# A change to a kernel

A Trainium2 kernel in raw Bass. Each change is traced through the code before it is run; then its result is given, and at the end why.

## The inputs

From the reference program:

~~~python
D_MODEL = 1024
BATCH = 1
SEQ = 256
DEPTH = 1
DEC_BATCH = 1
DEC_SEQ = 1024
PAST_LEN = 128
D_MIX = D_MODEL
CONV_W = D_MIX // 2
CONV_K = 3
N_HEADS = 4
V_DIM = (D_MIX // 2) // N_HEADS
QK_DIM = V_DIM // 2
QK_W = N_HEADS * QK_DIM
V_W = N_HEADS * V_DIM
N_GATES = 4
CHUNK = 128
N_EXPERTS = 16
EXPERT_FF = 1024
CAPACITY_FACTOR = 2
EPS = 1e-6
SPLITS = (CONV_W, 2 * CONV_W, 3 * CONV_W,
          3 * CONV_W + QK_W, 3 * CONV_W + 2 * QK_W,
          3 * CONV_W + 2 * QK_W + V_W, 3 * CONV_W + 2 * QK_W + 2 * V_W)
D_IN = 3 * CONV_W + 2 * QK_W + 2 * V_W + N_GATES * N_HEADS
kernel_name = "hybrid_conv_mlstm_ec_moe_encoder"
_drawn_inputs = setup_inputs
def setup_inputs(seed: int = 0) -> dict:
    key = jax.random.key(seed)
    ks = jax.random.split(key, 16)
    f32 = jnp.float32
    x_prompt = jax.random.normal(ks[0], (BATCH, SEQ, D_MODEL), f32)
    x_sample = jax.random.normal(ks[1], (DEC_BATCH, DEC_SEQ, D_MODEL), f32)
    norm1_g = 1.0 + 0.05 * jax.random.normal(ks[2], (DEPTH, D_MODEL), f32)
    w_in = jax.random.normal(ks[3], (DEPTH, D_MODEL, D_IN), f32) * D_MODEL ** -0.5
    conv_w = jax.random.normal(ks[4], (DEPTH, CONV_K, CONV_W), f32) * CONV_K ** -0.5
    i_bias = 0.1 * jax.random.normal(ks[5], (DEPTH, 2, N_HEADS), f32)
    f_bias = jnp.linspace(3.0, 6.0, N_HEADS, dtype=f32)[None, None, :] + \
        0.1 * jax.random.normal(ks[6], (DEPTH, 2, N_HEADS), f32)
    gate_bias = jnp.stack([i_bias[:, 0], f_bias[:, 0], i_bias[:, 1], f_bias[:, 1]], axis=1)
    head_norm_g = 1.0 + 0.05 * jax.random.normal(ks[7], (DEPTH, V_W), f32)
    w_out = jax.random.normal(ks[8], (DEPTH, D_MIX, D_MODEL), f32) * D_MIX ** -0.5
    norm2_g = 1.0 + 0.05 * jax.random.normal(ks[9], (DEPTH, D_MODEL), f32)
    w_router = jax.random.normal(ks[10], (DEPTH, D_MODEL, N_EXPERTS), f32) * D_MODEL ** -0.5
    w_gate = jax.random.normal(ks[11], (DEPTH, N_EXPERTS, D_MODEL, EXPERT_FF), f32) * D_MODEL ** -0.5
    w_up = jax.random.normal(ks[12], (DEPTH, N_EXPERTS, D_MODEL, EXPERT_FF), f32) * D_MODEL ** -0.5
    w_down = jax.random.normal(ks[13], (DEPTH, N_EXPERTS, EXPERT_FF, D_MODEL), f32) * EXPERT_FF ** -0.5
    final_g = 1.0 + 0.05 * jax.random.normal(ks[14], (D_MODEL,), f32)
    return {"x_prompt": x_prompt, "x_sample": x_sample, "norm1_g": norm1_g, "w_in": w_in,
            "conv_w": conv_w, "gate_bias": gate_bias, "head_norm_g": head_norm_g, "w_out": w_out,
            "norm2_g": norm2_g, "w_router": w_router, "w_gate": w_gate, "w_up": w_up,
            "w_down": w_down, "final_g": final_g}
def setup_inputs(seed=0):
    import zlib
    import numpy as np
    out = dict(_drawn_inputs(seed))
    spreads = {}
    factors = {'head_norm_g': 2.889, 'norm2_g': 3.206}
    for name, (base, spread) in spreads.items():
        noise = np.random.default_rng([zlib.crc32(name.encode()), seed]).standard_normal(out[name].shape)
        drawn = base * np.exp(spread * noise) if base else spread * noise
        out[name] = __import__('jax').numpy.asarray(drawn.astype(out[name].dtype))
    for name, factor in factors.items():
        out[name] = (out[name] * factor).astype(out[name].dtype)
    return out
~~~

## The kernel

This version passes the check below. Parts that the changes do not touch are left out, as marked.

~~~python
from contextlib import ExitStack
import concourse.bass as bass
from concourse import mybir
ALU = mybir.AluOpType
ACT = mybir.ActivationFunctionType
AX_X = mybir.AxisListType.X
F32 = mybir.dt.float32
F32R = mybir.dt.float32r
BF16 = mybir.dt.bfloat16
U32 = mybir.dt.uint32
P = 128
NEG = -1.0e30
# ... lines 13 to 19 left out
def hybrid_conv_mlstm_moe(nc, x_prompt, x_sample, norm1_g, w_in, conv_w, gate_bias, head_norm_g, w_out,
                          norm2_g, w_router, w_gate, w_up, w_down, final_g, y_prompt, y_sample):
    D = x_prompt.shape[2]
    SP_, SS_ = x_prompt.shape[1], x_sample.shape[1]
    T = SP_ + SS_
    KD = D // P
    NT = T // P
    NTP = SP_ // P
# ... lines 28 to 33 left out
    NE = w_gate.shape[1]
    FF = w_gate.shape[3]
    KF = FF // P
    CAPP, CAPS = 2 * SP_ // NE, 2 * SS_ // NE
    NC = CAPP + CAPS
# ... lines 39 to 46 left out
    y_chunk = [y_prompt[0, t * P:(t + 1) * P, :] for t in range(NTP)] + \
# ... lines 48 to 56 left out
    acc_d = nc.dram_tensor("acc_d", (T, D), F32).ap()
    tok_d = nc.dram_tensor("tok_d", (T, D), F32).ap()
    groups = [(0, SP_)] + [(SP_ + i * 512, 512) for i in range(SS_ // 512)]
    BATCHES = [(0, 2), (2, 6), (6, NT)]
# ... lines 61 to 64 left out
    CH = 256
# ... lines 66 to 71 left out
    for j, (kind, _, part) in enumerate(chunks):
# ... lines 73 to 86 left out
    staged = [i for i, g in enumerate(pgroups) if g[1] in ("k", "q", "v", "o", "gb")]
    stage_no = {i: s for s, i in enumerate(staged)}
    of_chunk = {j: [i for i, g in enumerate(pgroups) if g[0] == j] for j in range(-1, NCH)}
# ... lines 90 to 93 left out
    with out:
        def sem(name):
            return out.enter_context(nc.semaphore(name))
        def keep(name, shape, dt=F32):
            return out.enter_context(nc.sbuf_tensor(name, shape, dt))
        psum = out.enter_context(nc.psum_tensor("psum", [P, 8, 512], F32))
        ident = keep("ident", [P, P])
        colS = keep("colS", [P, 36, 40])
        zrow = keep("zrow", [ROWS, 1])
        aff = keep("aff", [P, NT, NE])
        logit_max = keep("logit_max", [P, NT, 4])
        HALF2, PROMPT = 32, 64
        SEL = PROMPT + NE
        AFF = keep("AFF", [SEL, SS_ // 2])
        GV = keep("GV", [SEL, P])
        GI = keep("GI", [SEL, P], U32)
        GIF = keep("GIF", [SEL, P])
        GV2 = keep("GV2", [NE, P])
        GI2 = keep("GI2", [NE, P])
# ... lines 113 to 118 stand in the diff
                for n, shape, dt in specs:
                    got[n] = s.enter_context(nc.sbuf_tensor(n, shape, dt))
                for part in inner:
                    with ExitStack() as t:
                        for n, shape, dt in part:
                            got[n] = t.enter_context(nc.sbuf_tensor(n, shape, dt))
            return got
        b = stage_buffers([
            ("hn_hi", [P, KD, T], F32R), ("hn_lo", [P, KD, T], F32R),
            ("wraw", [P, 2, KD, CH], F32), ("whi", [P, 2, KD, CH], F32R), ("wlo", [P, 2, KD, CH], F32R),
            ("stage", [P, NST, 512], F32),
            ("graw", [P, KD, 4 * H], F32), ("gbias", [P, 1], F32), ("cw", [P, 3, CW // P], F32),
            ("wg_hi", [P, KD, P], F32R), ("wg_lo", [P, KD, P], F32R), ("mst", [ROWS, NT], F32),
            ("st1", [P, 3, NT], F32)],
            [("xa", [P, NT, D], F32), ("g1", [P, D], F32), ("sq1", [P, D], F32)],
# ... lines 134 to 138 left out
        d = stage_buffers([
            ("woh", [P, KD, D], F32R), ("wol", [P, KD, D], F32R),
            ("masks", [P, 2, P], F32), ("hgb", [P, VW], F32), ("g2b", [P, D], F32), ("wr", [P, KD, NE], F32),
# ... lines 142 to 146 left out
            ("mix", [P, H, DV], F32), ("mxh", [P, 2, KD, P], F32R), ("mxl", [P, 2, KD, P], F32R),
            ("sm", [P, 2, 16], F32), ("ms", [P, 2, 3, H], F32), ("mt", [P, 2, 3, 1], F32)],
            [("woraw", [P, KD, D], F32)],
            [("xs", [P, 2, D], F32), ("x1", [P, 2, D], F32), ("tk", [P, 2, D], F32), ("tkT", [P, KD, P], F32),
             ("junk", [P, D], F32)])
        RAW, RING = 8, 6
        PIECE = KD * CH
# ... lines 154 to 166 stand in the diff
            "w_in0 w_in1 wg_hi wg_lo w_hi w_lo proj ev_act ev_dve st0 st1 st2 st3 "
            "soft rows_t rows_exp rows_nat rows_out colT_ps "
            "cst_in dcb_in col_done wo_in0 wo_in1 wo_hi wo_lo l1_0 l1_1 kT_ps wk_done u_ps st_upd st_out0 st_out1 "
            "ld0 ld1 ld_mix0 ld_mix1 ld_x0 ld_x1 padded masked qs_done s_ps x_done e_done sd_done num_ps "
            "den_done hb_done ht_done hsum og_done mix_done mixT_ps mxh_done mxl_done o_ps x1_done "
            "x1_out0 x1_out1 sum2 tk_done tk_out0 tk_out1 tkT_ps tkT_done "
# ... lines 173 to 179 stand in the diff
        ld_mix, ld_x = (S["ld_mix0"], S["ld_mix1"]), (S["ld_x0"], S["ld_x1"])
        wo_in, st_out = (S["wo_in0"], S["wo_in1"]), (S["st_out0"], S["st_out1"])
        x1_out, tk_out = (S["x1_out0"], S["x1_out1"]), (S["tk_out0"], S["tk_out1"])
        er = (S["er0"], S["er1"], S["er2"], S["er3"], S["er4"], S["er5"], S["er6"], S["er7"])
        f_in = (S["f_in0"], S["f_in1"], S["f_in2"], S["f_in3"], S["f_in4"])
        def barrier(eng, k):
            eng.drain().then_inc(S["bar"], 1)
            eng.wait_ge(S["bar"], 5 * k)
        def rows_of(row):
            return row.partition_broadcast(P).rearrange("p a n -> p (a n)")
        seqs = [(0, NTP), (NTP, NT)]
        fwd = list(range(NT))
        bwd = [c for lo, hi in seqs for c in range(hi - 1, lo - 1, -1)]
        starts = [lo for lo, _ in seqs]
        def natural(ap2, lo, hi):
            return ap2[:, lo * P:hi * P]
        def reverse(ap2, lo, hi):
            return ap2[:, hi * P - 1:lo * P - 1:-1] if lo else ap2[:, hi * P - 1::-1]
        ORDER = list(range(NTP, NT)) + list(range(NTP))
        NS = NT - NTP
        def tokens_of(n):
            return slice(ORDER[n] * P, (ORDER[n] + 1) * P)
# ... lines 202 to 204 left out
        NB = 12
        TOKEN_BANK, FIRST_BANKS = 7, (7, 6, 5)
        def raw_slot(s, j):
            return (4 * s + j) % RAW
        def raw_loads(s, j):
# ... lines 210 to 219 stand in the diff
            return psum[:, bank, 0:CH].rearrange("p (c j t) -> p c j t", c=2, j=4)
        block = out.enter_context(nc.Block())
        @block.sync
        def _(sp):
            for i, (lo, hi) in enumerate(BATCHES):
                for n in range(lo, hi):
                    sp.dma_start(b["xa"][:, n, :], x_chunk[n]).then_inc(x_in[i], 16)
                if i == 0:
                    sp.dma_start(b["g1"][:, :], rows_of(norm1_g)).then_inc(S["g1_in"], 16)
# ... lines 229 to 239 left out
            def load_state_step(i):
                if i == 0:
# ... lines 242 to 245 left out
                    with nc.allow_non_contiguous_dma(reason="decays by head"):
                        for half in range(2):
                            for dr in range(2):
                                for pr in range(2):
                                    r = 4 * dr + 2 * pr + half
                                    sp.dma_start(b["dcb"][64 * half:64 * half + 64, dr, pr, :],
                                                 decay_d[r:r + 1, :].partition_broadcast(64)
# ... lines 253 to 255 left out
                for dr, c in ((0, fwd[i]), (1, bwd[i])):
                    t = slice(c * P, (c + 1) * P)
# ... lines 258 to 272 left out
            barrier(sp, 1)
            def load_scan(n):
# ... lines 275 to 277 left out
                sp.dma_start(d["negm"][:, s, :, :], negm_d[:, t].partition_broadcast(P)).then_inc(ld[s], 16)
# ... lines 279 to 281 left out
                for half in range(2):
# ... lines 283 to 285 left out
                    sp.dma_start(d["inter"][rows, s, :, :], inter_d.rearrange("(r a) t -> a r t", a=2)[half, :, t]
                                 .partition_broadcast(64)).then_inc(ld[s], 16)
# ... lines 288 to 303 left out
            sp.dma_start(d["hgb"][:, :], rows_of(head_norm_g)).then_inc(S["cst_in"], 16)
            sp.dma_start(d["g2b"][:, :], rows_of(norm2_g)).then_inc(S["cst_in"], 16)
# ... lines 306 to 312 left out
            sp.wait_ge(S["wo_lo"], KD)
# ... lines 314 to 320 left out
            barrier(sp, 2)
            def load_weights(e, s, first=False):
                for j in range(NB):
                    if j >= RAW:
                        sp.wait_ge(S["elo"], NB * e + j - RAW + 1)
                    elif not first and j < 4:
                        sp.wait_ge(S["elo"], NB * e + j - 7)
                    elif not first:
                        sp.wait_ge(S["dn_ps"], 4 * e + j - 7)
                    raw = f["eraw"][:, raw_slot(s, j), :]
                    if j < 8:
                        w, i = (w_gate, w_up)[j % 2], j // 2
                        sp.dma_start(gate_up_tiles(raw), w[0, bass.ds(e, 1), :, i * CH:(i + 1) * CH]
                                     .rearrange("a (k p) n -> p (a k) n", p=P)).then_inc(er[raw_slot(s, j)], 16)
                    else:
                        q = j - 8
                        sp.dma_start(raw.rearrange("p (k n) -> p k n", k=2),
                                     w_down[0, bass.ds(e, 1), 2 * P * q:2 * P * (q + 1), :]
                                     .rearrange("a (k p) n -> p (a k) n", p=P)).then_inc(er[raw_slot(s, j)], 16)
            load_weights(0, 0, first=True)
            with sp.Fori(0, NE // 2 - 1) as g:
# ... lines 342 to 354 stand in the diff
            ch = Chain(pool, S["pool_ch"])
            ch(pool.memset(ident[:, :], 0.0))
            pool.affine_select(out=ident[:, :], in_=ident[:, :], compare_op=ALU.not_equal, fill=1.0, base=0,
                               pattern=[[-1, P]], channel_multiplier=1).then_inc(S["const"], 1)
            pool.memset(b["gbias"][:, :], 0.0).then_inc(S["zeroed"], 1)
            ch(pool.memset(zrow[:, :], 0.0))
# ... lines 361 to 363 left out
            for n in range(NT):
                pool.wait_ge(S["sumsq"], n + 1)
                pool.tensor_tensor(b["xa"][:, n, :], b["xa"][:, n, :], b["g1"][:, :], ALU.mult
# ... lines 367 to 371 left out
            def store_group(i):
                _, kind, part, m, t0, w = pgroups[i]
# ... lines 374 to 378 left out
                elif kind in ("v", "o"):
                    dst = (v_d if kind == "v" else o_d)[m * P:(m + 1) * P, part * CH:(part + 1) * CH]
# ... lines 381 to 383 left out
                if i == of_chunk[1][-1]:
                    pool.wait_ge(S["rows_nat"], 1)
                    pool.wait_ge(S["rows_exp"], 9)
                    with nc.allow_non_contiguous_dma(reason="one decay a chunk"):
                        for dr in range(2):
                            rows, dst = slice(32 * dr, 32 * dr + H), slice(4 * dr, 4 * dr + 4)
                            pool.dma_start(negm_d[dst, :], b["R"][rows, 4, :]).then_inc(S["rows_out"], 16)
                            pool.dma_start(inter_d[dst, :], b["R"][rows, 3, :]).then_inc(S["rows_out"], 16)
                            last = (P - 1, 0)[dr]
# ... lines 393 to 407 left out
            barrier(pool, 1)
            pool.memset(d["qz"][:, :, :, :], 0.0).then_inc(S["padded"], 1)
            ch(pool.memset(d["masks"][:, :, :], 0.0))
            ch(pool.affine_select(out=d["masks"][:, 0, :], in_=d["masks"][:, 0, :], compare_op=ALU.is_ge, fill=NEG,
                                  base=0, pattern=[[1, P]], channel_multiplier=-1))
            pool.affine_select(out=d["masks"][:, 1, :], in_=d["masks"][:, 1, :], compare_op=ALU.is_ge, fill=NEG,
                               base=0, pattern=[[-1, P]], channel_multiplier=1).then_inc(S["masked"], 1)
# ... lines 415 to 430 left out
            for n in range(NT + 1):
                if n + 1 < NT:
                    scale_queries(n + 1)
                if n >= 1:
# ... lines 435 to 437 left out
                    pool.dma_start(acc_d[t, :], d["x1"][:, m % 2, :]).then_inc(x1_out[m % 2], 16)
# ... lines 439 to 443 left out
            barrier(pool, 2)
# ... lines 445 to 447 left out
            acc_quarters = acc_d.rearrange("t (j n) -> (t j) n", j=4)
            def settle():
                pool.sem_inc(S["settled"], 1)
            def gather(e, copied):
                pool.tensor_copy(f["idx"][:, 0, :], IDX[:, bass.ds(e, 1), :].rearrange("p a n -> p (a n)")
                                 ).then_inc(S["idx_cp"], 1)
                pool.wait_ge(S["idx_cp"], copied + 1)
                settle()
                pool.indirect_dma_start(f["xg"][:, :], None, tok_d,
                                        bass.IndirectOffsetOnAxis(ap=f["idx"][:, 0, 0:1], axis=0)
                                        ).then_inc(S["gath"], 16)
                pool.indirect_dma_start(f["xgp"][:, :], None, tok_quarters,
                                        bass.IndirectOffsetOnAxis(ap=f["idx"][:, 0, 1:2], axis=0)
                                        ).then_inc(S["gath"], 16)
            def scatter(e):
                pool.wait_ge(S["y_done"], e + 1)
                settle()
                pool.indirect_dma_start(acc_d, bass.IndirectOffsetOnAxis(ap=f["idx"][:, 1, 0:1], axis=0),
                                        f["yt"][:, :], None, compute_op=ALU.add).then_inc(S["scat"], 16)
                pool.indirect_dma_start(acc_quarters, bass.IndirectOffsetOnAxis(ap=f["idx"][:, 1, 1:2], axis=0),
                                        f["yp"][:, :], None, compute_op=ALU.add).then_inc(S["scat"], 16)
            pool.wait_ge(S["sel_done"], 1)
            settle()
            gather(0, 0)
            def expert(e, first=False, last=False):
                if not last:
                    pool.wait_ge(S["exT_ps"], 3 * e + 3)
                    settle()
                    gather(e + 1, 1 + 3 * e)
                if first:
                    pool.wait_ge(S["sel_done"], 2)
                else:
                    scatter(e - 1)
                    pool.wait_ge(S["scat"], 32 * e)
                settle()
                pool.tensor_copy(f["idx"][:, 1, :], IDX[:, bass.ds(e, 1), :].rearrange("p a n -> p (a n)")
                                 ).then_inc(S["idx_cp"], 1)
                pool.tensor_copy(f["gcol"][:, :], GC[:, bass.ds(e, 1), :].rearrange("p a n -> p (a n)")
                                 ).then_inc(S["idx_cp"], 1)
                pool.wait_ge(S["idx_cp"], 1 + 3 * e + (2 if last else 3))
            expert(0, first=True)
            with pool.Fori(0, NE // 2 - 1) as g:
# ... lines 490 to 498 stand in the diff
            def tokens_high(n):
                act.wait_ge(S["xT_ps"], n + 1)
                act.activation(b["hn_hi"][:, :, n * P:(n + 1) * P], psum[:, 2 * (n % 3):2 * (n % 3) + 2, :]
                               .rearrange("p a (k t) -> p (a k) t", k=4), ACT.Copy).then_inc(S["hn_hi"], 1)
            for lo, hi in BATCHES:
                act.wait_ge(x_in[BATCHES.index((lo, hi))], 16 * (hi - lo))
                for n in range(lo, hi):
                    if n >= 1:
                        act.wait_ge(S["sumsq"], n)
                    act.activation(b["sq1"][:, :], b["xa"][:, n, :], ACT.Square, scale=D ** -0.5,
                                   accum_out=b["st1"][:, 0, n:n + 1]).then_inc(S["sumsq"], 1)
                if lo == 0:
                    for n in range(lo, hi):
                        tokens_high(n)
                elif hi < NT:
                    act.wait_ge(S["small_in"], 16 * 8)
                    act.wait_ge(S["zeroed"], 3)
                    for row, g in ((0, 0), (32, 2), (64, 1), (96, 3)):
                        w = act.activation(b["wg_hi"][:, :, row:row + H], b["graw"][:, :, g * H:(g + 1) * H], ACT.Copy)
                    w.then_inc(S["wg_hi"], 1)
            for n in range(BATCHES[0][1], NT):
                tokens_high(n)
            def split_high(j):
# ... lines 522 to 524 left out
                act.activation(b["whi"][:, j % 2, :, :], b["wraw"][:, j % 2, :, :], ACT.Copy).then_inc(S["w_hi"], 1)
            split_high(0)
            for j in range(-1, NCH):
                if 0 <= j < NCH - 1:
                    split_high(j + 1)
                for i in of_chunk[j]:
                    _, kind, part, m, t0, w = pgroups[i]
# ... lines 532 to 565 left out
                if j == 0:
                    act.wait_ge(S["zeroed"], 4)
                    for k, (q, src, scale) in enumerate(((1, b["GA"], 1.0), (3, b["LI"], 1.0), (2, b["LF"], -1.0))):
                        act.wait_ge(S["rows_t"], k + 1)
                        act.activation(b["R"][0:H, q, :], src[0:H, :], ACT.Exp, scale=scale).then_inc(S["rows_exp"], 1)
                        for lo, hi in seqs:
                            act.activation(reverse(b["R"][32:32 + H, q, :], lo, hi), natural(src[32:32 + H, :], lo, hi),
                                           ACT.Exp, scale=scale).then_inc(S["rows_exp"], 1)
# ... lines 574 to 580 left out
            barrier(act, 1)
# ... lines 582 to 586 left out
            def out_high(h):
                act.wait_ge(wo_in[h], 16)
                for k in range(4 * h, 4 * h + 4):
                    act.activation(d["woh"][:, k, :], d["woraw"][:, k, :], ACT.Copy).then_inc(S["wo_hi"], 1)
            exponentials(0)
            out_high(0)
            for n in range(NT + 2):
                if n < NT:
# ... lines 595 to 606 left out
                    for h in range(H):
                        i = act.activation(d["junkh"][:, h, :], d["ht"][:, h, :], ACT.Square, scale=DV ** -0.5,
                                           accum_out=d["ms"][:, n % 2, 0, h:h + 1])
# ... lines 610 to 615 left out
                    act.activation(d["mxh"][:, n % 2, 0:4, :], d["cvs"][:, n % 2, :, :], ACT.Copy
                                   ).then_inc(S["mxh_done"], 1)
                if n >= 2:
# ... lines 619 to 621 left out
                    act.activation(d["tkT"][:, :, :], psum[:, 1:3, :].rearrange("p a (k t) -> p (a k) t", k=4),
                                   ACT.Copy).then_inc(S["tkT_done"], 1)
                if n >= 2:
                    m = n - 2
                    act.wait_ge(S["lgmax"], m + 1)
                    act.activation(aff[:, m, :], psum[:, 3, 0:NE], ACT.Exp, bias=logit_max[:, m, 0:1],
                                   accum_out=logit_max[:, m, 1:2]).then_inc(S["exps"], 1)
                if 1 <= n <= NT:
# ... lines 630 to 633 left out
                    act.activation(d["junk"][:, :], d["x1"][:, m % 2, :], ACT.Square, scale=D ** -0.5,
                                   accum_out=d["mt"][:, m % 2, 0, :]).then_inc(S["sum2"], 1)
                if n < NT:
                    act.wait_ge(S["mixT_ps"], n + 1)
                    act.activation(d["mxh"][:, n % 2, 4:8, :], psum[:, 5, :].rearrange("p (k t) -> p k t", k=4),
                                   ACT.Copy).then_inc(S["mxh_done"], 1)
            barrier(act, 2)
            def high(e, s, h3, j, first=False):
# ... lines 642 to 644 left out
                elif not first and j < 2:
                    act.wait_ge(S["gu_ps"], 8 * e)
                elif not first:
                    act.wait_ge(S["dn_ps"], 4 * e + j - 5)
                act.activation(f["ehi"][:, j % RING, :], f["eraw"][:, raw_slot(s, j), :], ACT.Copy
# ... lines 650 to 669 stand in the diff
                tokens_high(0, 0, g, FIRST_BANKS[g])
            narrow_tokens(0, 0)
            def expert(e, s, h3, first=False, last=False):
                def ahead(j):
                    if not last:
                        high(e + 1, 1 - s, h3 + 3 * s, j)
                if not first:
                    y_out(e - 1)
                high(e, s, h3, 5, first)
                for p in range(4):
# ... lines 680 to 687 left out
                    act.activation(f["hc"][:, 2 * p:2 * p + 2, 0, :], f["hid"][:, 2 * p:2 * p + 2, 0:CAPS], ACT.Copy
                                   ).then_inc(S["hc_hi"], 1)
                    act.activation(f["hbf"][:, 2 * p:2 * p + 2, :], f["hid"][:, 2 * p:2 * p + 2, 0:CAPS], ACT.Copy
                                   ).then_inc(S["hb_bf"], 1)
                    if p < 3:
                        high(e, s, h3, 2 * p + 7)
                        if not last:
# ... lines 695 to 700 stand in the diff
                    ahead(j)
            expert(0, 0, 0, first=True)
            with act.Fori(0, NE // 2 - 1) as g:
# ... lines 704 to 717 stand in the diff
            def inverse_root(r, v, t):
                ch(dve.tensor_scalar(v, v, EPS, None, ALU.add))
                ch(dve.tensor_scalar(r.bitcast(U32), v.bitcast(U32), -0.5, float(0x5f3759df), ALU.mult, ALU.add))
                c = 1.0
                for _ in range(3):
                    ch(dve.tensor_tensor(t, r, r, ALU.mult))
                    ch(dve.tensor_tensor(t, t, v, ALU.mult))
                    ch(dve.scalar_tensor_tensor(r, t, -3.0 * c * c, r, ALU.add, ALU.mult))
                    c = -2.0 * c ** 3
                ch(dve.tensor_scalar(r, r, 1.0 / c, None, ALU.mult))
            def tokens_low(n):
                dve.wait_ge(S["hn_hi"], n + 1)
                dve.tensor_tensor(b["hn_lo"][:, :, n * P:(n + 1) * P], psum[:, 2 * (n % 3):2 * (n % 3) + 2, :]
                                  .rearrange("p a (k t) -> p (a k) t", k=4),
                                  b["hn_hi"][:, :, n * P:(n + 1) * P].bitcast(F32), ALU.subtract
                                  ).then_inc(S["hn_lo"], 1)
            for lo, hi in BATCHES:
                dve.wait_ge(S["sumsq"], hi)
                inverse_root(b["st1"][:, 1, lo:hi], b["st1"][:, 0, lo:hi], b["st1"][:, 2, lo:hi])
                for n in range(lo, hi):
                    dve.wait_ge(S["xg_done"], n + 1)
                    dve.tensor_scalar(b["xa"][:, n, :], b["xa"][:, n, :], b["st1"][:, 1, n:n + 1], None, ALU.mult
                                      ).then_inc(S["xn_done"], 1)
                if 0 < lo and hi < NT:
                    dve.wait_ge(S["wg_hi"], 1)
                    for row, g in ((0, 0), (32, 2), (64, 1), (96, 3)):
                        w = dve.tensor_tensor(b["wg_lo"][:, :, row:row + H], b["graw"][:, :, g * H:(g + 1) * H],
                                              b["wg_hi"][:, :, row:row + H].bitcast(F32), ALU.subtract)
                    w.then_inc(S["wg_lo"], 1)
                if hi < NT:
                    for n in range(lo, hi):
                        tokens_low(n)
            for n in range(*BATCHES[-1]):
                tokens_low(n)
            def split_low(j):
                dve.wait_ge(S["w_hi"], j + 1)
                dve.tensor_tensor(b["wlo"][:, j % 2, :, :], b["wraw"][:, j % 2, :, :],
                                  b["whi"][:, j % 2, :, :].bitcast(F32), ALU.subtract).then_inc(S["w_lo"], 1)
# ... lines 756 to 759 left out
            def gate_rows():
# ... lines 761 to 787 left out
                dve.tensor_tensor(by_chunk(b["GA"]), by_chunk(b["LI"]), ends, ALU.subtract).then_inc(S["rows_t"], 1)
# ... lines 789 to 799 left out
                dve.tensor_tensor(b["LF"][:, :], b["LF"][:, :], b["MM"][:, :], ALU.add).then_inc(S["rows_t"], 1)
# ... lines 801 to 832 left out
            for j in range(-1, NCH):
# ... lines 834 to 847 left out
                for i in of_chunk[j]:
# ... lines 849 to 852 left out
                    _, kind, part, m, t0, w = pgroups[i]
# ... lines 854 to 878 left out
            barrier(dve, 1)
# ... lines 880 to 891 left out
            def residual(n, h):
# ... lines 893 to 898 left out
                dve.tensor_tensor(d["x1"][:, n % 2, 512 * h:512 * h + 512], psum[:, 6 + h, :],
                                  d["xs"][:, n % 2, 512 * h:512 * h + 512], ALU.add).then_inc(S["x1_done"], 1)
# ... lines 901 to 920 left out
            def out_low(h):
                for k in range(4 * h, 4 * h + 4):
                    dve.wait_ge(S["wo_hi"], k + 1)
                    dve.tensor_tensor(d["wol"][:, k, :], d["woraw"][:, k, :], d["woh"][:, k, :].bitcast(F32),
                                      ALU.subtract).then_inc(S["wo_lo"], 1)
# ... lines 926 to 929 left out
            for n in range(NT + 2):
# ... lines 931 to 988 left out
                if n < NT:
                    dve.wait_ge(S["mxh_done"], 2 * n + 2)
                    dve.tensor_tensor(d["mxl"][:, s, 4:8, :], psum[:, 5, :].rearrange("p (k t) -> p k t", k=4),
                                      d["mxh"][:, s, 4:8, :].bitcast(F32), ALU.subtract).then_inc(S["mxl_done"], 1)
                if 1 <= n <= NT:
# ... lines 994 to 998 left out
                    inverse_root(d["mt"][:, q, 1, :], d["mt"][:, q, 0, :], d["mt"][:, q, 2, :])
# ... lines 1000 to 1002 left out
                    dve.scalar_tensor_tensor(d["tk"][:, q, :], d["x1"][:, q, :], d["mt"][:, q, 1, :], d["g2b"][:, :],
                                             ALU.mult, ALU.mult).then_inc(S["tk_done"], 1)
                if n == NT:
                    choose(both_halves, half, CAPS, 4, 8)
                if n >= 2:
                    m = n - 2
                    dve.wait_ge(S["exps"], m + 1)
                    ch(dve.reciprocal(logit_max[:, m, 2:3], logit_max[:, m, 1:2]))
                    dve.tensor_scalar(aff[:, m, :], aff[:, m, :], logit_max[:, m, 2:3], None, ALU.mult
                                      ).then_inc(S["aff_done"], 1)
            barrier(dve, 2)
            choose(both_halves, half, CAPS, 8, CAPS // 8)
            dve.tensor_copy(GIF[0:NE, :], GI[0:NE, :])
            dve.tensor_copy(GV2[:, :], GV[HALF2:HALF2 + NE, ::-1])
            ch(dve.tensor_scalar(GI2[:, :], GI[HALF2:HALF2 + NE, ::-1], float(half), None, ALU.add))
            dve.tensor_tensor(from_first[:, :], GV[0:NE, :], GV2[:, :], ALU.is_ge)
            ch(dve.tensor_tensor(GIF[0:NE, :], GIF[0:NE, :], GI2[:, :], ALU.subtract))
            ch(dve.tensor_tensor(GV[0:NE, :], GV[0:NE, :], GV2[:, :], ALU.max))
            ch(dve.tensor_tensor(GIF[0:NE, :], GIF[0:NE, :], from_first[:, :], ALU.mult))
            dve.scalar_tensor_tensor(GIF[0:NE, :], GIF[0:NE, :], float(SP_), GI2[:, :], ALU.add, ALU.add
                                     ).then_inc(S["topk"], 1)
            dve.wait_ge(S["affT_ps"], 2)
            ch(dve.tensor_copy(AFF[PROMPT:SEL, 0:SP_], psum[0:NE, 1, 0:SP_]))
            choose(slice(PROMPT, SEL), SP_, CAPP, 0, CAPP // 8)
            dve.tensor_copy(GV[PROMPT:SEL, CAPP:P].rearrange("p (a n) -> p a n", n=CAPP),
                            GV[PROMPT:SEL, 0:CAPP].rearrange("p (a n) -> p a n", a=1).to_broadcast([NE, 3, CAPP]))
            for j in range(4):
                i = dve.tensor_scalar(GIF[PROMPT:SEL, CAPP * j:CAPP * (j + 1)], GI[PROMPT:SEL, 0:CAPP], 4.0, float(j),
                                      ALU.mult, ALU.add)
            i.then_inc(S["topk"], 1)
            def by_expert(t2):
# ... lines 1034 to 1039 stand in the diff
                dve.wait_ge(S["ehi"], NB * e + j + 1)
                dve.tensor_tensor(f["elo"][:, j % RING, :], f["eraw"][:, raw_slot(s, j), :],
# ... lines 1042 to 1049 stand in the diff
                base = 2 * (i % 2)
                both = psum[:, base:base + 2, 0:2 * NC].rearrange("p a (t n) -> p a n t", t=2)
                dve.tensor_reduce(f["gu"][:, (i // 2) % 2, i % 2, :, :], both, AX_X, ALU.add).then_inc(S["gu_add"], 1)
            def hidden(e, p, first):
                dve.wait_ge(S["sg_done"], 4 * e + p + 1)
                if not first:
                    dve.wait_ge(S["dn_ps"], 4 * e + p - 3)
                dve.tensor_tensor(f["hid"][:, 2 * p:2 * p + 2, :], f["sg"][:, :, :], f["gu"][:, p % 2, :, 1, :], ALU.mult
                                  ).then_inc(S["hid_done"], 1)
            def hidden_low(e, p):
                dve.wait_ge(S["hc_hi"], 4 * e + p + 1)
                dve.tensor_tensor(f["hc"][:, 2 * p:2 * p + 2, 1, :], f["hid"][:, 2 * p:2 * p + 2, 0:CAPS],
                                  f["hc"][:, 2 * p:2 * p + 2, 0, :].bitcast(F32), ALU.subtract
# ... lines 1063 to 1069 left out
            def expert(e, s, first=False, last=False):
                for p in range(4):
# ... lines 1072 to 1074 left out
                    else:
                        hidden_low(e, p - 1)
                        low(e, s, 2 * p + 4)
                        if p < 3 and not last:
# ... lines 1079 to 1082 left out
                    if p == 3 and not last:
# ... lines 1084 to 1086 left out
                if not last:
                    for j in range(5):
                        low(e + 1, 1 - s, j)
            expert(0, 0, first=True)
            with dve.Fori(0, NE // 2 - 1) as g:
# ... lines 1092 to 1106 stand in the diff
            def transpose_tokens(n):
                pe.wait_ge(S["xn_done"], n + 1)
                if n >= 3:
                    pe.wait_ge(S["hn_lo"], n - 2)
                for k in range(KD):
# ... lines 1112 to 1136 left out
            for n in range(BATCHES[1][1]):
                transpose_tokens(n)
            for i, (j, kind, part, m, t0, w) in enumerate(pgroups):
# ... lines 1140 to 1186 left out
            barrier(pe, 1)
# ... lines 1188 to 1270 left out
            barrier(pe, 2)
# ... lines 1272 to 1274 left out
            def token_columns(e, g, bank):
# ... lines 1276 to 1282 left out
                tr.then_inc(S["exT_ps"], 1)
            def products(o, j, c, x, xb):
                hi = gate_up_tiles(f["ehi"][:, j % RING, :])
                lo = gate_up_tiles(f["elo"][:, j % RING, :])
                for k in range(KD):
                    pe.matmul(o[:, 0:2 * NC], hi[:, k, c], x[:, k, :, :].rearrange("p a t -> p (a t)"),
                              start=(k == 0), stop=False, skip_group_check=True)
                for k in range(KD):
                    mm = pe.matmul(o[:, NC:2 * NC], lo[:, k, c], xb[:, k, :], start=False, stop=(k == KD - 1),
                                   skip_group_check=True)
                return mm
            def down(e, s, q):
                j = 8 + q
                pe.wait_ge(S["elo"], NB * e + j + 1)
                pe.wait_ge(S["hc_lo"], 4 * e + q + 1)
                pe.wait_ge(S["hb_bf"], 4 * e + q + 1)
                for kk in range(2):
                    k = 2 * q + kk
                    for h in range(2):
                        c = slice(kk * D + 512 * h, kk * D + 512 * h + 512)
# ... lines 1303 to 1305 left out
                        pe.matmul(o, f["hbf"][:, k, :], f["elo"][:, j % RING, c], start=False, stop=(k == KF - 1))
                for kk in range(2):
                    k = 2 * q + kk
                    for i in range(4):
                        c = slice(kk * D + CH * i, kk * D + CH * (i + 1))
                        mm = pe.matmul(psum[CAPP * i:CAPP * (i + 1), 6, 0:CH], f["hid"][:, k, CAPS:NC],
                                       f["eraw"][:, raw_slot(s, j), c], start=(k == 0), stop=(k == KF - 1))
                mm.then_inc(S["dn_ps"], 1)
            for g in range(3):
                token_columns(0, g, FIRST_BANKS[g])
            def expert(e, s, first=False, last=False):
                pe.wait_ge(S["xc_lo"], 3 * e + 3)
                pe.wait_ge(S["xb_done"], e + 1)
                for p in range(4):
                    pe.wait_ge(S["elo"], NB * e + 2 * p + 2)
                    for m in range(2):
                        i = 2 * p + m
# ... lines 1323 to 1329 stand in the diff
                if not first:
                    pe.wait_ge(S["y_done"], e)
                for q in range(4):
                    down(e, s, q)
            expert(0, 0, first=True)
            with pe.Fori(0, NE // 2 - 1) as g:
# ... lines 1336 to 1342 stand in the diff
    import numpy as _np
    import concourse.bacc as _bacc
    from concourse import mybir as _mybir
    from concourse.bass_utils import run_bass_kernel_spmd as _run
    nc = _bacc.Bacc("TRN2", target_bir_lowering=False, num_devices=1)
# ... lines 1348 to 1352 left out
    outs = [("y_prompt", inputs["x_prompt"].shape), ("y_sample", inputs["x_sample"].shape)]
# ... lines 1354 to 1357 left out
    return tuple(r.results[0][f"out_{name}_dram"] for name, _ in outs)
~~~

## The check

Each version is built for the chip and then run in the instruction-level simulator with its race detector on. The run must end, and the outputs must be finite and agree with the reference within bounds. A version can fail by a data race, a semaphore race, a deadlock, NaN or inf, wrong values, a read of memory that it has not written, or a refusal by the build. The simulator fills memory that was never written with NaN and refuses most reads of bytes that still belong to an earlier tile.

## Change 1, to the kernel above

~~~diff
--- before.py
+++ after.py
@@ -113,6 +113,7 @@
         from_first = keep("from_first", [NE, P])
         GC = keep("GC", [P, NE, 2])
         IDX = keep("IDX", [P, NE, 2], U32)
+        last_idx = keep("last_idx", [P, 1], U32)
         def stage_buffers(specs, *inner):
             got = {}
             with ExitStack() as s:
@@ -154,13 +155,26 @@
         f = stage_buffers([
             ("eraw", [P, RAW, PIECE], F32), ("ehi", [P, RING, PIECE], F32R), ("elo", [P, RING, PIECE], BF16),
             ("xg", [P, D], F32), ("xgp", [P, CH], F32),
-            ("xc", [P, 2, KD, 2, NC], F32R), ("xb", [P, 2, KD, NC], BF16),
+            ("xc1", [P, KD, 2, NC], F32R), ("xb", [P, 2, KD, NC], BF16),
             ("gu", [P, 2, 2, 2, NC], F32), ("sg", [P, 2, NC], F32), ("hid", [P, KF, NC], F32),
             ("hc", [P, KF, 2, CAPS], F32R), ("hbf", [P, KF, CAPS], BF16),
             ("yt", [P, D], F32), ("yp", [P, CH], F32),
-            ("idx", [P, 2, 2], U32), ("gcol", [P, 2], F32)])
-        z = stage_buffers([("fx", [P, NT, D], F32), ("fq", [P, D], F32), ("gf", [P, D], F32),
-                           ("fs", [P, 4, NT], F32)])
+            ("idx", [P, 2, 2], U32), ("gcol", [P, 2], F32)],
+            [("xc0", [P, KD, 2, NC], F32R)],
+            [("spare", [P, KD * 2 * NC], F32)])
+        xc = (f["xc0"], f["xc1"])
+        spare = f["spare"]
+        same_token = spare[:, 2 * D:2 * D + P]
+        fs = spare[:, 2 * D + P:2 * D + P + 3 * NT].rearrange("p (a n) -> p a n", a=3)
+        fl = spare[:, 2 * D + 2 * P:2 * D + 2 * P + 8].rearrange("p (a n) -> p a n", a=4)
+        gains = colS[:, :, :].rearrange("p a c -> p (a c)")
+        gf, gfq = gains[:, 0:D], gains[:, D:D + CH]
+        FINAL = [0, 1, 8, 9, 2, 3, 4, 5, 6, 7]
+        FINAL_BATCHES = [(0, 4), (4, NT)]
+        def final_tile(n):
+            if n < 8:
+                return f["eraw"][:, n // 2, D * (n % 2):D * (n % 2) + D]
+            return spare[:, D * (n - 8):D * (n - 8) + D]
         S = {n: sem("s_" + n) for n in (
             "bar act_ch dve_ch pool_ch "
             "x_in0 x_in1 x_in2 g1_in xg_done const zeroed small_in sumsq xn_done xT_ps hn_hi hn_lo "
@@ -173,7 +187,7 @@
             "lg_ps lgmax exps aff_done affT_ps topk selT_ps sel_done "
             "er0 er1 er2 er3 er4 er5 er6 er7 ehi elo idx_cp gath exT_ps xc_hi xc_lo xb_done "
             "gu_ps gu_add sg_done hid_done hc_hi hc_lo hb_bf dn_ps y_done scat settled "
-            "gf_in f_in0 f_in1 f_in2 f_in3 f_in4 f_sum f_y f_out").split()}
+            "gf_in f_in0 f_in1 f_in2 f_in3 f_in4 f_sum f_y f_out f_gath f_same f_row f_sq f_quart f_done f_set").split()}
         x_in = (S["x_in0"], S["x_in1"], S["x_in2"])
         w_ind, stg = (S["w_in0"], S["w_in1"]), (S["st0"], S["st1"], S["st2"], S["st3"])
         l1, ld = (S["l1_0"], S["l1_1"]), (S["ld0"], S["ld1"])
@@ -210,10 +224,10 @@
             return (4 * s + j) // RAW + s
         def gate_up_tiles(t2):
             return t2.rearrange("p (k n) -> p k n", k=KD)
-        def token_slots(xc, g):
+        def token_slots(x, g):
             if g < 2:
-                return xc[:, 4 * g:4 * g + 4, 0:CAPS]
-            return xc[:, :, CAPS:NC].rearrange("p (j c) t -> p c j t", c=2)
+                return x[:, 4 * g:4 * g + 4, 0:CAPS]
+            return x[:, :, CAPS:NC].rearrange("p (j c) t -> p c j t", c=2)
         def token_psum(bank, g):
             if g < 2:
                 return psum[:, bank, :].rearrange("p (k t) -> p k t", k=4)
@@ -342,13 +356,18 @@
                 load_weights(2 * g + 1, 1)
                 load_weights(2 * g + 2, 0)
             load_weights(NE - 1, 1)
-            barrier(sp, 3)
-            sp.dma_start(z["gf"][:, :], rows_of(final_g.rearrange("(a d) -> a d", a=1))).then_inc(S["gf_in"], 16)
-            for n in range(NT):
-                sp.dma_start(z["fx"][:, n, :], acc_d[n * P:(n + 1) * P, :]).then_inc(f_in[n // 2], 16)
-            for n in range(NT):
-                sp.wait_ge(S["f_y"], n + 1)
-                sp.dma_start(y_chunk[n], z["fx"][:, n, :]).then_inc(S["f_out"], 16)
+            sp.dma_start(gf, rows_of(final_g.rearrange("(a d) -> a d", a=1))).then_inc(S["gf_in"], 16)
+            for j in range(4):
+                sp.dma_start(gfq[32 * j:32 * j + 32, :], final_g.rearrange("(a d) -> a d", a=1)[:, CH * j:CH * (j + 1)]
+                             .partition_broadcast(32).rearrange("p a n -> p (a n)")).then_inc(S["gf_in"], 16)
+            sp.wait_ge(S["scat"], 32 * (NE - 1))
+            for k, n in enumerate(FINAL):
+                if n < 8:
+                    sp.wait_ge(S["elo"], NB * (NE - 1) + 4 + n // 2 + 1)
+                sp.dma_start(final_tile(n), acc_d[n * P:(n + 1) * P, :]).then_inc(f_in[k // 2], 16)
+            for k, n in enumerate(FINAL):
+                sp.wait_ge(S["f_y"], k + 1)
+                sp.dma_start(y_chunk[n], final_tile(n)).then_inc(S["f_out"], 16)
             sp.wait_ge(S["f_out"], 16 * NT)
         @block.gpsimd
         def _(pool):
@@ -490,9 +509,32 @@
                 expert(2 * g + 1)
                 expert(2 * g + 2)
             expert(NE - 1, last=True)
-            scatter(NE - 1)
-            pool.wait_ge(S["scat"], 32 * NE)
-            barrier(pool, 3)
+            pool.wait_ge(S["exT_ps"], 3 * NE)
+            settle()
+            pool.indirect_dma_start(f["xg"][:, :], None, acc_d, bass.IndirectOffsetOnAxis(ap=f["idx"][:, 1, 0:1], axis=0)
+                                    ).then_inc(S["f_gath"], 16)
+            pool.indirect_dma_start(f["xgp"][:, :], None, acc_quarters,
+                                    bass.IndirectOffsetOnAxis(ap=f["idx"][:, 1, 1:2], axis=0)
+                                    ).then_inc(S["f_gath"], 16)
+            ch(pool.memset(same_token, 0.0))
+            m4 = same_token.rearrange("p (a t) -> p a t", a=4)
+            for j in range(4):
+                i = pool.affine_select(out=m4, in_=m4, compare_op=ALU.not_equal, fill=1.0, base=-32 * j,
+                                       pattern=[[0, 4], [-1, 32]], channel_multiplier=1)
+                if j < 3:
+                    ch(i)
+            i.then_inc(S["f_same"], 1)
+            y_quarters = y_prompt[0].rearrange("t (j n) -> (t j) n", j=4)
+            pool.wait_ge(S["f_out"], 16 * NT)
+            pool.wait_ge(S["f_done"], 1)
+            settle()
+            pool.indirect_dma_start(y_sample[0], bass.IndirectOffsetOnAxis(ap=last_idx[:, 0:1], axis=0),
+                                    f["yt"][:, :], None).then_inc(S["f_set"], 16)
+            pool.wait_ge(S["f_done"], 2)
+            settle()
+            pool.indirect_dma_start(y_quarters, bass.IndirectOffsetOnAxis(ap=f["idx"][:, 1, 1:2], axis=0),
+                                    f["yp"][:, :], None).then_inc(S["f_set"], 16)
+            pool.wait_ge(S["f_set"], 32)
         @block.scalar
         def _(act):
             ch = Chain(act, S["act_ch"])
@@ -650,20 +692,27 @@
                                ).then_inc(S["ehi"], 1)
             def narrow_tokens(e, s):
                 act.wait_ge(S["xc_hi"], 3 * e + 3)
-                act.activation(f["xb"][:, s, :, :], f["xc"][:, s, :, 0, :].bitcast(F32), ACT.Copy
+                act.activation(f["xb"][:, s, :, :], xc[s][:, :, 0, :].bitcast(F32), ACT.Copy
                                ).then_inc(S["xb_done"], 1)
             def tokens_high(e, s, g, bank):
                 act.wait_ge(S["exT_ps"], 3 * e + g + 1)
-                act.activation(token_slots(f["xc"][:, s, :, 0, :], g), token_psum(bank, g), ACT.Copy
+                act.activation(token_slots(xc[s][:, :, 0, :], g), token_psum(bank, g), ACT.Copy
                                ).then_inc(S["xc_hi"], 1)
-            def y_out(e, last=False):
+            def y_out(e):
                 act.wait_ge(S["dn_ps"], 4 * e + 4)
-                act.wait_ge(S["idx_cp"], 1 + 3 * e + (2 if last else 3))
+                act.wait_ge(S["idx_cp"], 1 + 3 * e + 3)
                 for h in range(2):
                     act.activation(f["yt"][:, 512 * h:512 * h + 512], psum[:, 4 + h, :], ACT.Copy,
                                    scale=f["gcol"][:, 0:1])
                 act.activation(f["yp"][:, :], psum[:, 6, 0:CH], ACT.Copy, scale=f["gcol"][:, 1:2]
                                ).then_inc(S["y_done"], 1)
+            def final_sums(k0, k1):
+                for k in range(k0, k1):
+                    act.wait_ge(f_in[k // 2], 32)
+                    if k >= 1:
+                        act.wait_ge(S["f_sum"], k)
+                    act.activation(f["yt"][:, :], final_tile(FINAL[k]), ACT.Square, scale=D ** -0.5,
+                                   accum_out=fs[:, 0, k:k + 1]).then_inc(S["f_sum"], 1)
             for j in range(5):
                 high(0, 0, 0, j, True)
             for g in range(3):
@@ -695,6 +744,8 @@
                             tokens_high(e + 1, 1 - s, p, TOKEN_BANK)
                             if p == 2:
                                 narrow_tokens(e + 1, 1 - s)
+                        elif p == 2:
+                            final_sums(*FINAL_BATCHES[0])
                     else:
                         ahead(1)
                 for j in range(2, 5):
@@ -704,14 +755,13 @@
                 expert(2 * g + 1, 1, 3 * g)
                 expert(2 * g + 2, 0, 3 * g + 3)
             expert(NE - 1, 1, 3 * (NE // 2 - 1), last=True)
-            y_out(NE - 1, last=True)
-            barrier(act, 3)
-            for n in range(NT):
-                act.wait_ge(f_in[n // 2], 16 * 2)
-                if n >= 1:
-                    act.wait_ge(S["f_sum"], n)
-                act.activation(z["fq"][:, :], z["fx"][:, n, :], ACT.Square, scale=D ** -0.5,
-                               accum_out=z["fs"][:, 0, n:n + 1]).then_inc(S["f_sum"], 1)
+            final_sums(*FINAL_BATCHES[1])
+            act.wait_ge(S["f_row"], 1)
+            act.activation(psum[:, 2, 0:CH], f["yp"][:, :], ACT.Square, scale=D ** -0.5, accum_out=fl[:, 3, 0:1]
+                           ).then_inc(S["f_sq"], 1)
+            act.wait_ge(S["f_row"], 3)
+            act.activation(psum[:, 0:2, :].rearrange("p a n -> p (a n)"), f["yt"][:, :], ACT.Square, scale=D ** -0.5,
+                           accum_out=fl[:, 0, 0:1]).then_inc(S["f_sq"], 1)
         @block.vector
         def _(dve):
             ch = Chain(dve, S["dve_ch"])
@@ -1034,6 +1084,7 @@
                 return t2.rearrange("p (a n) -> p n a", n=PROMPT)[:, 0:NE, :]
             dve.wait_ge(S["selT_ps"], 1)
             dve.tensor_copy(IDX[:, :, :], by_expert(psum[:, 5, 0:2 * PROMPT])).then_inc(S["sel_done"], 1)
+            dve.tensor_scalar(last_idx[:, :], psum[:, 5, NE - 1:NE], -float(SP_), None, ALU.add)
             dve.wait_ge(S["selT_ps"], 2)
             dve.tensor_copy(GC[:, :, :], by_expert(psum[:, 4, 0:2 * PROMPT])).then_inc(S["sel_done"], 1)
             def low(e, s, j):
@@ -1042,8 +1093,8 @@
                                   f["ehi"][:, j % RING, :].bitcast(F32), ALU.subtract).then_inc(S["elo"], 1)
             def tokens_low(e, s, g, bank):
                 dve.wait_ge(S["xc_hi"], 3 * e + g + 1)
-                dve.tensor_tensor(token_slots(f["xc"][:, s, :, 1, :], g), token_psum(bank, g),
-                                  token_slots(f["xc"][:, s, :, 0, :], g).bitcast(F32), ALU.subtract
+                dve.tensor_tensor(token_slots(xc[s][:, :, 1, :], g), token_psum(bank, g),
+                                  token_slots(xc[s][:, :, 0, :], g).bitcast(F32), ALU.subtract
                                   ).then_inc(S["xc_lo"], 1)
             def sum_up(e, i):
                 dve.wait_ge(S["gu_ps"], 8 * e + i + 1)
@@ -1092,15 +1143,30 @@
                 expert(2 * g + 1, 1)
                 expert(2 * g + 2, 0)
             expert(NE - 1, 1, last=True)
-            barrier(dve, 3)
-            dve.wait_ge(S["gf_in"], 16)
-            for n in range(NT):
-                if n in [lo for lo, _ in BATCHES]:
-                    c = slice(*[batch for batch in BATCHES if batch[0] == n][0])
-                    dve.wait_ge(S["f_sum"], c.stop)
-                    inverse_root(z["fs"][:, 1, c], z["fs"][:, 0, c], z["fs"][:, 2, c])
-                dve.scalar_tensor_tensor(z["fx"][:, n, :], z["fx"][:, n, :], z["fs"][:, 1, n:n + 1], z["gf"][:, :],
-                                         ALU.mult, ALU.mult).then_inc(S["f_y"], 1)
+            dve.wait_ge(S["gf_in"], 16 * 5)
+            for k0, k1 in FINAL_BATCHES:
+                dve.wait_ge(S["f_sum"], k1)
+                inverse_root(fs[:, 1, k0:k1], fs[:, 0, k0:k1], fs[:, 2, k0:k1])
+                for k in range(k0, k1):
+                    y = final_tile(FINAL[k])
+                    dve.scalar_tensor_tensor(y, y, fs[:, 1, k:k + 1], gf, ALU.mult, ALU.mult).then_inc(S["f_y"], 1)
+            dve.wait_ge(S["dn_ps"], 4 * NE)
+            dve.wait_ge(S["idx_cp"], 3 * NE)
+            dve.wait_ge(S["f_gath"], 32)
+            dve.scalar_tensor_tensor(f["yp"][:, :], psum[:, 6, 0:CH], f["gcol"][:, 1:2], f["xgp"][:, :],
+                                     ALU.mult, ALU.add).then_inc(S["f_row"], 1)
+            for h in range(2):
+                c = slice(512 * h, 512 * h + 512)
+                dve.scalar_tensor_tensor(f["yt"][:, c], psum[:, 4 + h, :], f["gcol"][:, 0:1], f["xg"][:, c],
+                                         ALU.mult, ALU.add).then_inc(S["f_row"], 1)
+            dve.wait_ge(S["f_quart"], 1)
+            dve.tensor_copy(fl[:, 0, 1:2], psum[:, 7, 0:1])
+            dve.wait_ge(S["f_sq"], 2)
+            inverse_root(fl[:, 1, :], fl[:, 0, :], fl[:, 2, :])
+            dve.scalar_tensor_tensor(f["yt"][:, :], f["yt"][:, :], fl[:, 1, 0:1], gf, ALU.mult, ALU.mult
+                                     ).then_inc(S["f_done"], 1)
+            dve.scalar_tensor_tensor(f["yp"][:, :], f["yp"][:, :], fl[:, 1, 1:2], gfq, ALU.mult, ALU.mult
+                                     ).then_inc(S["f_done"], 1)
         @block.tensor
         def _(pe):
             pe.wait_ge(S["const"], 1)
@@ -1323,7 +1389,7 @@
                         pe.wait_ge(S["gu_add"], 8 * e + i + 1)
                         for a in range(2):
                             mm = products(psum[:, 2 * (i % 2) + a, :], 2 * p + a, slice(m * P, (m + 1) * P),
-                                          f["xc"][:, s, :, :, :], f["xb"][:, s, :, :])
+                                          xc[s][:, :, :, :], f["xb"][:, s, :, :])
                         mm.then_inc(S["gu_ps"], 1)
                         if i in (1, 4, 6) and not last:
                             token_columns(e + 1, (1, 4, 6).index(i), TOKEN_BANK)
@@ -1336,7 +1402,9 @@
                 expert(2 * g + 1, 1)
                 expert(2 * g + 2, 0)
             expert(NE - 1, 1, last=True)
-            barrier(pe, 3)
+            pe.wait_ge(S["f_same"], 1)
+            pe.wait_ge(S["f_sq"], 1)
+            pe.matmul(psum[:, 7, 0:1], same_token, fl[:, 3, 0:1], start=True, stop=True).then_inc(S["f_quart"], 1)
 _INS = ['x_prompt', 'x_sample', 'norm1_g', 'w_in', 'conv_w', 'gate_bias', 'head_norm_g', 'w_out', 'norm2_g',
         'w_router', 'w_gate', 'w_up', 'w_down', 'final_g']
 def kernel(**inputs):
~~~

### Trace

1. The hunks in order.
 - `last_idx` [P,1] U32 is added.
 - Stage buffers: `xc` is split into `xc1` (outer) and `xc0` (inner part), with `spare` overlaying `xc0`. `z` is gone. Views `same_token`, `fs`, `fl`, `gf`, `gfq` and `final_tile` appear, plus seven semaphores.
 - `token_slots` renames its argument.
 - sync: barrier 3 is removed, gains load into `colS`, and ten `acc_d` tiles load under `scat` and `elo` waits.
 - gpsimd: the last scatter is replaced by gathers from `acc_d`, a mask build and two indirect writes to `y_sample` and `y_quarters`.
 - scalar: `final_sums` runs inside the last expert, then squares into PSUM banks 2, 0 and 1.
 - vector: `last_idx`, final scaling, last rows.
 - tensor: a [128x128]x[128x1] matmul into bank 7.

2. Sizes. NC = 32 + 128 = 160, KD = 8. `xc0` is 8*2*160 = 2560 floats, and `spare` is 2560 as well. Views: tiles at 0..2047, `same_token` 2048..2175, `fs` 2176..2205 (3*NT = 30), `fl` 2304..2311. All fit without overlap. `gains` is 36*40 = 1440 floats, and `gf` plus `gfq` take 1280. `eraw` slots hold PIECE = 2048 floats, two tiles each, so n = 0..7 uses slots 0..3. Space: the f stage shrinks or stays level, z vanishes, and `last_idx` adds 4 bytes of payload. No sum is made here.

3. Is `eraw` slot reuse safe? Expert 15 has s = 1, so j uses slot (4+j)%8: j=0..3 → slots 4..7, j=4..7 → 0..3, j=8..11 → 4..7. Tiles n = 0,1 overwrite slot 0, which held j=4. The wait is `elo >= 12*15+4+n//2+1`, that is j=4 low done for n//2=0. `elo` reads `eraw`, and `ehi` was awaited before it. The `down` matmul reads `eraw` directly for j=8..11, in slots 4..7 only. Slots 0..3 also held expert 14's j=8..11 (s=0 gives slots 0..3), read by its `down`; the loader waited on `dn_ps` before overwriting them with expert 15's j=4..7. Closed.

4. Is `spare` free when it is written? `xc0` belongs to s=0, last used by expert 14's products. sync waits `scat >= 480`, which needs scatter(14), needing `y_done` 15, needing `dn_ps` 60. `dn_ps` comes after all of expert 14's products on the in-order PE queue. DVE and ACT accesses to `xc0` (`tokens_low`, `narrow_tokens` for expert 14) precede those products through `xc_lo` and `xb_done`. Tiles 8 and 9 are safe. Pool's memset of `same_token` comes after `expert(NE-1,last=True)`, which waits `scat` 32*15 = 480. ACT writes `fs` after `f_in[0]`, which is a load issued after `scat`. Closed.

5. `scat` at 480: the pool issues scatter(14) inside `expert(15)`, then waits 480. Thus `acc_d` holds 0..14 everywhere. No expert-15 scatter follows, so the sync loads of `acc_d` race nothing, and the gathers from `acc_d` are reads.

6. Gathers into `xg` and `xgp`: `exT_ps >= 48` means expert 15's transposes were done, the last readers of those buffers. `idx[:,1,:]` holds expert 15's index from `tensor_copy`, awaited by `idx_cp >= 1+45+2 = 48`. DVE waits `3*NE` = 48, matching.

7. `yt` use. `final_sums` writes `yt` as a junk output. Scatter(14) reads `yt`; `f_in[0]` follows `scat` 480. Batch (0,4) executes in ACT at p==2 of expert 15. Is there a deadlock? FINAL[0..3] = 0,1,8,9. Tiles 0,1 need `elo >= 185`, i.e. expert 15's j=4. Before this point ACT has `high(15, 2p+7)` with p=0,1,2 → j=7,9,11, so ehi up to 11 is issued, though ehi's own RING wait may depend on `dn_ps`. Tiles 8,9 need no `elo`. `low(e,s,2p+4)` at p=1 gives j=6, so j=4 is done by expert 14's `for j in range(5)`. Scatter(14) needs `y_out(14)`, issued at expert 15's start on ACT. The sync queue: FINAL order 0,1,8,9,2,... so the first four loads precede the `elo` wait for tile 2 (needs 186, j=5). ACT's `final_sums` needs only f_in0 and f_in1, both loaded first. Pool before scatter(14): `expert(15,last)` skips the `exT_ps` wait. But sync's `load_weights(15)` must finish: its j=8..11 need `elo >= 180+j-7` = up to 184, hence j=3 of expert 15. Satisfied. No cycle.

8. The second batch on ACT: tiles 2..7 need `elo` 186..188, i.e. j=5,6,7 by DVE within expert 15, which do not wait on `final_sums`. They follow `high` calls already issued. Each f_in is incremented by exactly two DMAs, 32, and `final_sums` waits 32. Closed. ACT self-order on `yt` is handled by `f_sum >= k`.

9. `gains` overlay `colS`. Who reads `colS` last? Its use is in stages before barrier 2 as far as printed names suggest (gate columns); the sync loads come after `load_weights(15)`, well past barrier 2. Any stage-three reader would lie in left-out lines, none of which is shown. `gf_in` gets five DMAs, 80; DVE waits 80. The broadcast for `gfq`: rows 32j..32j+31 take final_g[CH*j..]. The slots of a prompt token quarter must have partition 32j+t hold quarter j: GIF at CAPP*j = 4*idx + j. It agrees. `final_g` has shape (1024,), so the rearrange gives (1,1024). Closed.

10. DVE: `fs[:,1,k0:k1]` is a 2-D view. `inverse_root` bitcasts to U32, fine for a F32 slice. Its result goes through `ch`, which waits. `fs[:,1,k:k+1]` is a [P,1] pointer. Sync stores after `f_y >= k+1` in k order. `final_tile` was read by ACT's square before `f_sum >= k1`. Closed.

11. Last rows. DVE writes `yp` = psum bank 6 * gcol1 + xgp. `yp`'s former reader is scatter(14), complete since `f_in` via `scat`. `yt` is overwritten after `f_sum` 10. PSUM banks 4, 5, 6 are read after `dn_ps` 64. ACT has no `y_out(15)`, so none of its reads collide. `gcol` for expert 15 is ready. ACT squares `yp` into bank 2: bank 2 was last read by DVE's `sum_up` of products, written by PE. Is it ordered? `f_row >= 1` follows DVE's `dn_ps >= 64` wait and all DVE sums. ACT's `yt` square into banks 0-1 waits `f_row >= 3`. Output of 1024 floats spans two banks, as ACT/DVE already do with reads. Fine.

12. `fl`. ACT writes fl[:,3,0] and fl[:,0,0]; PE multiplies `same_token` by fl[:,3,0:1]. Both are F32. The mask element (p,m) is 1 where p - 32j - (m%32) = 0, i.e. p%32 = m%32. That sums four quarters of a prompt row. Bank 7 was last the token transpose bank, with readers finished before expert 15's products. The accumulator of an ACT instruction is signalled by its `f_sq`, as in `final_sums`.
 `f_sq` waits: PE waits 1, ACT increments 1 then 2 from one engine, in order. DVE waits 2.

13. Who writes what `inverse_root(fl[:,1,:], fl[:,0,:], fl[:,2,:])` reads? `fl` is 4 rows of 2: fl[:,0,0] from ACT, fl[:,0,1] from DVE's `tensor_copy` of bank 7. The copy has neither `ch` nor a semaphore, and the next DVE instruction is `inverse_root`'s first `ch(dve.tensor_scalar(v, v, EPS,...))`, which reads fl[:,0,1]. Between them is only `wait_ge(S["f_sq"], 2)`, incremented by ACT, whose waits are `f_row` 3, not this copy. The Vector page of the Trainium skill states that a same-engine read after write with no semaphore between is unsafe and was measured stale, and that a wait is no engine instruction. Does `Chain` wait before each call? Its definition is left out. In the passing code, `dve.tensor_copy(GIF[0:NE, :], GI[0:NE, :])`, a copy of GV2, then `ch(...GI2...)`, then `from_first` reading GV2: the bare GV2 copy is read two instructions later with a `ch` in between. A chain's wait on `GI2`'s own completion also covers earlier in-order instructions. So the pattern there puts a `ch` wait between the bare write and its reader. `choose(...)` followed by bare copies of GI likewise depends on waits after. That suits a `ch` which increments and then waits after its instruction.

14. Under that reading, `ch(i)` increments and waits for `i` after issue, and the bare copy before `inverse_root` has nothing ordering it. Compare pool: `ch(pool.memset(ident...))` then a bare `affine_select` relying on the wait after the memset. That also matches wait-after, since the bare second instruction reads what the first wrote. So the copy's write of fl[:,0,1:2] and the read of it in `tensor_scalar(v, v, EPS)` are unordered.

15. Remaining: `last_idx` reads bank 5 after `selT_ps` 1. Bank 5 is overwritten by PE's token work at FIRST_BANKS (7,6,5), g=2. That lies in left-out lines of `token_columns`, but `sel_done` 1 is incremented by the IDX copy before `last_idx` reads. Pool's gather(0,0) starts at `sel_done` 1, then `gath`, then PE transposes into bank 7, then 6, then 5. DVE has `wait selT_ps 2` and the GC copy following. PE's bank-5 write needs `gath`, whose indirect DMA waits, besides Pool's own `idx_cp`, only on `sel_done` 1; no printed line orders it behind the `last_idx` read. That is a second possible unordered pair, though `token_columns`'s waits are not printed. The final indices: `last_idx` is expert 15's sample token minus 256, in y_sample range. Pool waits `f_out` 160 before overwriting rows, then `f_done`.

16. Forecast: the copy into fl[:,0,1:2] is followed by its read on the same engine without any completion wait, on every schedule; the race detector should report it. The `last_idx` read of bank 5 is a second, earlier candidate of the same kind. Values, slots, deadlock and bounds all came out clean.

Verdict before the run: it fails with a data race (chance of passing: 12 in 100).

### Result

The version failed with a data race.

~~~text
PsumBankConflict: PSUM bank conflict (core 0): PE WRITE(psum) and the earlier DVE READ(psum) both use PSUM bank 5, partitions 0-31, and nothing orders them: the earlier instruction is DVE instruction #862 and engine PE is only synchronized with DVE instructions through #861.
Prior Instruction I-3775 : DVE TensorScalarPtr out=[dt.uint32@last_idx_set:[[1, 128], [1, 1]]] in=[dt.float32@psum_set+2575:[[4096, 128], [1, 1]], -256] op0=AluOpType.add reverse0=False op1=AluOpType.bypass reverse1=False apply_transpose=False is_tensor_scalar_addr=False is_scalar_tensor_tensor=False is_tensor_tensor_scan=False negate_second_output=False 
Current Instruction I-7934 :  PE Matmult wait:S[s_gath]>=32 out=[dt.float32@psum_set+2560:[[4096, 128], [1, 128]]] in=[dt.float32@ident_set:[[128, 128], [1, 128]], dt.float32@xgp_set:[[256, 128], [1, 128]]] start_tensor_calc=True stop_tensor_calc=True is_transpose=True tile_size=(128, 128) tile_position=(0, 0) 
~~~

## Trying a fix

Step 15 found this pair: DVE instruction #862 is the `last_idx` read, offset 2575 in bank 5, and PE, after `s_gath` reached 32, writes there from 2560. The `sel_done` increment sits on the copy before it, #861. The read must precede that increment. Steps 13 and 14's bare copy into `fl` needs its own wait.

~~~diff
--- before.py
+++ after.py
@@ -1084,6 +1084,6 @@
                 return t2.rearrange("p (a n) -> p n a", n=PROMPT)[:, 0:NE, :]
             dve.wait_ge(S["selT_ps"], 1)
+            dve.tensor_scalar(last_idx[:, :], psum[:, 5, NE - 1:NE], -float(SP_), None, ALU.add)
             dve.tensor_copy(IDX[:, :, :], by_expert(psum[:, 5, 0:2 * PROMPT])).then_inc(S["sel_done"], 1)
-            dve.tensor_scalar(last_idx[:, :], psum[:, 5, NE - 1:NE], -float(SP_), None, ALU.add)
             dve.wait_ge(S["selT_ps"], 2)
             dve.tensor_copy(GC[:, :, :], by_expert(psum[:, 4, 0:2 * PROMPT])).then_inc(S["sel_done"], 1)
@@ -1161,5 +1161,5 @@
                                          ALU.mult, ALU.add).then_inc(S["f_row"], 1)
             dve.wait_ge(S["f_quart"], 1)
-            dve.tensor_copy(fl[:, 0, 1:2], psum[:, 7, 0:1])
+            ch(dve.tensor_copy(fl[:, 0, 1:2], psum[:, 7, 0:1]))
             dve.wait_ge(S["f_sq"], 2)
             inverse_root(fl[:, 1, :], fl[:, 0, :], fl[:, 2, :])
~~~

Pool's wait on `sel_done` now covers the `last_idx` read as well as the `IDX` copy, and the gather carries that order to PE. The wrapped copy finishes before `inverse_root` reads `fl`. No named semaphore changes its count; only the vector chain gains one step. The residual risk is the long tail after expert 15, which the first stop hid: overlaid buffers, indirect stores and left-out readers of `colS`. The printed counts and waits there hold, so a pass is likely. Chance of passing: 80 in 100.

The patched version passed the check.

The pass confirms that, with `last_idx` read ahead of the `IDX` copy, `sel_done` 1 covers both; the patched version was not run on a chip. It cures the bank 5 fault and gives up nothing but the place of one short read before that increment. Moving the increment onto the `last_idx` read would also serve. The `ch` hunk was not tested alone and rests on the left-out `Chain`.

## Why change 1 failed

The rule that decides the case is in the message, and the Trainium skill's PSUM page states it too: two engines must be kept apart by bank and quadrant. In the printed lines of the passing kernel, the `IDX` copy was the last DVE reader of bank 5 before PE's transpose of `xgp` into it, and it carried the increment itself.

On a chip an overlap gives `PSUM_COLLISION` and wrong reads. Here two gathers stand between, each with a fixed cost of about 2 µs on the DMA page, so the short read has likely finished. Harm is possible but unsettled, and not run.

The trace in hindsight. The forecast was right, but the cause ranked first was not the reported one. Step 15 found the real pair.

Step 16 is false in calling it a candidate "of the same kind": it is a PSUM bank conflict between two engines, whereas the `fl[:, 0, 1:2]` pair is an SBUF read after write on one engine.

Steps 13 and 14 rested on the left-out `Chain`. Their missing wait is likely a real later fault, by the measurement that step 13 cites. The failing run did not report it, and the patched version has `ch(dve.tensor_copy(...))` there, so no run shows what the bare copy does. Step 15 rested partly on the left-out `token_columns`; the message settles that doubt.

To carry over. When a change adds a PSUM access after the instruction whose increment releases the bank, follow that semaphore to the next access of the same bank and quadrant on another engine and check that the new access, too, is covered.
